# A change to a kernel

A Trainium2 kernel in Tile. Each change is traced through the code before it is run; then its result is given, and at the end why.

## The inputs

From the reference program:

~~~python
D_MODEL = 1024
BATCH = 1
SEQ = 128
DEPTH = 2
DEC_BATCH = 1
DEC_SEQ = 1024
PAST_LEN = 128
GRID_W = 64
HEAD_DIM = 64
N_ATT_HEADS = 4
ATT_WIDTH = N_ATT_HEADS * 2 * HEAD_DIM
N_FOURIER_GROUPS = 4
FOURIER_GROUP_DIM = 64
FOURIER_WIDTH = N_FOURIER_GROUPS * FOURIER_GROUP_DIM
N_GMLP_HEADS = 4
GMLP_HEAD_DIM = 64
GMLP_WIDTH = N_GMLP_HEADS * GMLP_HEAD_DIM
CHUNK = 128
MIX_WIDTH = ATT_WIDTH + FOURIER_WIDTH + GMLP_WIDTH
IN_WIDTH = 4 * ATT_WIDTH + 2 * FOURIER_WIDTH + 3 * GMLP_WIDTH
ROPE_THETA = 10000.0
DEEPNORM_ALPHA = (2.0 * DEPTH) ** 0.25
DEEPNORM_BETA = (8.0 * DEPTH) ** -0.25
LN_EPS = 1e-5
RMS_EPS = 1e-5
BLOCK_Q = 128
kernel_name = 'hybrid_diffattn_fnet_gmlp_flow_step'
_drawn_inputs = setup_inputs
def setup_inputs(seed: int = 0) -> dict:
    key = jax.random.key(seed)
    ks = jax.random.split(key, 20)
    f32 = jnp.float32
    def nrm(k, shape, s):
        return jax.random.normal(k, shape, f32) * s
    return {
        'x_prompt': nrm(ks[0], (BATCH, SEQ, D_MODEL), 1.0),
        'x_sample': nrm(ks[1], (DEC_BATCH, DEC_SEQ, D_MODEL), 1.0),
        'c': nrm(ks[2], (DEC_BATCH, D_MODEL), 1.0),
        'cache_k': nrm(ks[3], (DEC_BATCH, DEPTH, N_ATT_HEADS, PAST_LEN, 2 * HEAD_DIM), 1.0),
        'cache_v': nrm(ks[4], (DEC_BATCH, DEPTH, N_ATT_HEADS, PAST_LEN, 2 * HEAD_DIM), 1.0),
        'c_ctx': nrm(ks[5], (D_MODEL,), 1.0),
        'w_ada': nrm(ks[6], (DEPTH, D_MODEL, 3 * D_MODEL), D_MODEL ** -0.5),
        'b_ada': nrm(ks[7], (DEPTH, 3 * D_MODEL), 0.02),
        'w_in': nrm(ks[8], (DEPTH, D_MODEL, IN_WIDTH), D_MODEL ** -0.5),
        'w_out': nrm(ks[9], (DEPTH, MIX_WIDTH, D_MODEL), DEEPNORM_BETA * MIX_WIDTH ** -0.5),
        'lam_q1': nrm(ks[10], (DEPTH, HEAD_DIM), 0.1),
        'lam_k1': nrm(ks[11], (DEPTH, HEAD_DIM), 0.1),
        'lam_q2': nrm(ks[12], (DEPTH, HEAD_DIM), 0.1),
        'lam_k2': nrm(ks[13], (DEPTH, HEAD_DIM), 0.1),
        'subln_w': 1.0 + nrm(ks[14], (DEPTH, 2 * HEAD_DIM), 0.02),
        'fourier_w': nrm(ks[15], (DEPTH, N_FOURIER_GROUPS, FOURIER_GROUP_DIM, FOURIER_GROUP_DIM), FOURIER_GROUP_DIM ** -0.5),
        'gmlp_ws': nrm(ks[16], (DEPTH, N_GMLP_HEADS, CHUNK, CHUNK), CHUNK ** -0.5),
        'gmlp_bs': nrm(ks[17], (DEPTH, N_GMLP_HEADS, CHUNK), 0.02),
        'ln_g': 1.0 + nrm(ks[18], (DEPTH, D_MODEL), 0.02),
        'ln_b': nrm(ks[19], (DEPTH, D_MODEL), 0.02),
    }
def setup_inputs(seed=0):
    import zlib
    import numpy as np
    out = dict(_drawn_inputs(seed))
    spreads = {}
    factors = {'cache_k': 6.319,
     'cache_v': 5.984,
     'lam_q1': 8.0,
     'lam_k1': 8.0,
     'lam_q2': 5.034,
     'lam_k2': 4.164,
     'subln_w': 8.0,
     'gmlp_bs': 8.0}
    for name, (base, spread) in spreads.items():
        noise = np.random.default_rng([zlib.crc32(name.encode()), seed]).standard_normal(out[name].shape)
        drawn = base * np.exp(spread * noise) if base else spread * noise
        out[name] = __import__('jax').numpy.asarray(drawn.astype(out[name].dtype))
    for name, factor in factors.items():
        out[name] = (out[name] * factor).astype(out[name].dtype)
    return out
~~~

## The kernel

This version passes the check below. Parts that the changes do not touch are left out, as marked.

~~~python
import math
from contextlib import ExitStack
import numpy as np
import concourse.bass as bass
import concourse.tile as tile
from concourse import mybir
from concourse._compat import with_exitstack
F32 = mybir.dt.float32
F32R = mybir.dt.float32r
AF = mybir.ActivationFunctionType
ALU = mybir.AluOpType
AX = mybir.AxisListType
D = 1024
L = 2
H = 4
SEQ_S = 1024
SEQ_P = 128
NT = 9
TOK = 1152
CH = 384
KT = 8
ALPHA = (2.0 * L) ** 0.25
LN_EPS = 1e-5
# ... lines 24 to 40 stand in the diff
    cp = ctx.enter_context(tc.tile_pool(name="cp", bufs=1))
    hp = ctx.enter_context(tc.tile_pool(name="hp", bufs=1))
    wp = ctx.enter_context(tc.tile_pool(name="wp", bufs=3))
    bp = ctx.enter_context(tc.tile_pool(name="bp", bufs=1))
    st = ctx.enter_context(tc.tile_pool(name="st", bufs=4))
    ps = ctx.enter_context(tc.tile_pool(name="ps", bufs=1, space=bass.MemoryType.PSUM))
    dr = ctx.enter_context(tc.tile_pool(name="dr", bufs=1, space=bass.MemoryType.DRAM))
    def psS(shape=(128, 3, 512), name="S"):
        return ps.tile(list(shape), F32, name=name, tag="S", bufs=2)
    def psM(shape=(128, 512), name="mm"):
        return ps.tile(list(shape), F32, name=name, tag="mm", bufs=2)
    def tW(shape, name="w", dt=F32R):
        return wp.tile(list(shape), dt, name=name, tag="W", bufs=3)
    def tX(shape, name="x", dt=F32):
        tag = X_TAGS.get(name, "X")
        return wp.tile(list(shape), dt, name=name, tag=tag, bufs=X_BUFS[tag])
    def tB(tag, shape, name, dt=F32R):
        return bp.tile(list(shape), dt, name=name, tag=tag, bufs=2)
    def tR(shape=(128, TOK), name="r", dt=F32):
        return bp.tile(list(shape), dt, name=name, tag="R", bufs=3)
    def tP(shape=(128, TOK), name="p", dt=F32):
        return bp.tile(list(shape), dt, name=name, tag="P", bufs=3)
    def tA(shape=(128, 2, NT, 256), name="a", dt=F32R):
        return bp.tile(list(shape), dt, name=name, tag="A", bufs=1)
    def small(shape, name, bufs=3, dt=F32):
        return st.tile(list(shape), dt, name=name, tag=name, bufs=bufs)
    cs = cp.tile([128, 256], F32, name="cs")
    sp.dma_start(cs, cst[:, 0:256])
    ident, onesm = cs[:, 0:128], cs[:, 128:256]
    rp = cp.tile([128, 2, SEQ_S], F32, name="rp")
    epsr = cp.tile([128, 1], F32, name="epsr")
    halfn = cp.tile([128, 1], F32, name="halfn")
    dve.memset(epsr, RMS_EPS)
    dve.memset(halfn, -0.5)
    sel2 = cp.tile([128, 2, 2], F32, name="sel2")
    dve.memset(sel2, 0.0)
# ... lines 77 to 82 stand in the diff
    mix_d = [dr.tile([128, NT, 6, 128], F32, name=f"mix_{l}") for l in range(L)]
# ... lines 84 to 111 stand in the diff
        return ba
    def mods_finish(l, part, acc, ba):
        for n in range(2):
            dve.tensor_tensor(ba[:, n * 512:(n + 1) * 512], acc[n], ba[:, n * 512:(n + 1) * 512], op=ALU.add)
        if part == 2:
            sp.dma_start(gate_d[l], ba)
            return
        pt = psM((128, KT, 2), "modt")
        for kt in range(KT):
            pe.transpose(pt[:, kt, :], ba[:, kt * 128:(kt + 1) * 128], ident[0:2, 0:2])
        if part == 1:
# ... lines 123 to 171 stand in the diff
        for i in range(2):
            dve.bn_stats(bs[:, i], src[:, i * 512:(i + 1) * 512])
        mv = small([128, 2], "mv")
        dve.bn_aggr(mv, bs)
        rs = small([128, 2], "rs")
        dve.tensor_scalar(rs[:, 0:1], mv[:, 1:2], LN_EPS, None, op0=ALU.add)
        pool.tensor_tensor(rs[:, 1:2], rs[:, 0:1], halfn, op=ALU.pow)
        return mv[:, 0:1], rs[:, 1:2]
    def normalize(dst, src, on_act=False):
        mu, rstd = norm_stats(src)
        if on_act:
            nb = small([128, 1], "nb")
            dve.scalar_tensor_tensor(nb, mu, -1.0, rstd, op0=ALU.mult, op1=ALU.mult)
            act.activation(dst, src, AF.Identity, bias=nb, scale=rstd)
# ... lines 186 to 194 stand in the diff
        for c in range(3):
            Hc[c] = hp.tile([128, 2, KT, CH], F32R, name=f"H{c}", tag=f"H{c}", bufs=1)
    def make_h(l, t, xn):
        cnd = 1 if t == 8 else 0
        c, o = t // 3, (t % 3) * 128
        for half in range(2):
            ks = slice(half * 4, half * 4 + 4)
            h32 = tX([128, 4, 128], "h32")
            pt = psS((128, 4, 128), "xt")
            for j in range(4):
                kt = half * 4 + j
                pe.transpose(pt[:, j, :], xn[:, kt * 128:(kt + 1) * 128], ident)
            for j in range(4):
                kt = half * 4 + j
                sc, sh = modT[l][:, 1, kt, cnd:cnd + 1], modT[l][:, 0, kt, cnd:cnd + 1]
                if half == 0 or l:
                    act.activation(h32[:, j], pt[:, j], AF.Identity, bias=sh, scale=sc)
                else:
                    dve.tensor_scalar(h32[:, j], pt[:, j], sc, sh, op0=ALU.mult, op1=ALU.add)
# ... lines 214 to 240 stand in the diff
        z = psM((128, len(ts), 256), "zt")
        for i, t in enumerate(ts):
# ... lines 243 to 253 stand in the diff
        act.activation(tmp, tmp, AF.Ln, bias=1.0)
        act.activation(tmp, tmp, AF.Exp, scale=-1.0)
        dve.tensor_tensor(dst, z, tmp, op=ALU.mult)
    def rotate(z, c, scale, dst, prompt):
        n = CH if c < 2 else 256
        zz = tX([128, CH], "zz")
        sh = tX([128, CH], "sh")
        act.activation(zz, z, AF.Copy, scale=scale)
        if c == 2:
            act.activation(prompt, zz[:, 256:384], AF.Copy)
        sl = slice(c * CH, c * CH + n)
# ... lines 265 to 275 left out
    class KUnit:
        def __init__(self, l, h):
            self.u = (l, U_K + h)
            self.l, self.h = l, h
        def begin(self):
            K = self.K = tB("K", [128, 2, TOK], "K")
            kp = self.kp = small([128, 128], "kp", 2)
            kc = tX([128, 128], "kc")
            sp.dma_start(kc, ckT[self.l, self.h])
            split_k(K, slice(SEQ_S, TOK), kc)
            res["k", self.l, self.h] = K, kp
        def chunk(self, c, z):
            r = rotate(z, c, 1.0, None, self.kp)
            split_k(self.K, slice(c * CH, c * CH + r.shape[1]), r)
            if c == 2:
                sp.dma_start(new_k[self.l, self.h], self.kp)
    class QUnit:
        def __init__(self, l, h):
            self.u = (l, U_Q + h)
            self.key = ("q", l, h)
        def begin(self):
            self.r, self.p = tR(name="qr"), small([128, 128], "qp", 2)
            res[self.key] = self.r, self.p
        def chunk(self, c, z):
            rotate(z, c, 0.125, self.r, self.p)
    class VUnit:
        def __init__(self, l, h):
            self.u = (l, U_V + h)
            self.l, self.h = l, h
        def begin(self):
            V = self.V = tB("V", [128, 2, NT, 128], "V")
            self.vp = small([128, 128], "vp", 2)
            vc = tX([128, 128], "vc")
            sp.dma_start(vc, cv[self.l, self.h])
            act.activation(V[:, 0, 8], vc, AF.Copy)
# ... lines 311 to 319 stand in the diff
            n = 3 if c < 2 else 2
            sl = slice(3 * c, 3 * c + n)
            act.activation(V[:, 0, sl], pt[:, :n], AF.Copy)
            if c == 2:
                act.activation(self.vp, pt[:, 2], AF.Copy)
                sp.dma_start(new_v[self.l, self.h], self.vp)
            dve.tensor_tensor(V[:, 1, sl], pt[:, :n], f(V[:, 0, sl]), op=ALU.subtract)
    class GUnit:
        def __init__(self, l, u, key):
            self.u = (l, u)
            self.key = key
        def begin(self):
            self.gs = res[self.key] = tR(name="gs")
        def chunk(self, c, z):
            silu_to(self.gs[:, c * CH:(c + 1) * CH], z, tX([128, CH], "gt"))
    finished = set()
# ... lines 336 to 360 stand in the diff
        def fill(self, ns):
            self.debt += ns
            while self.gens and self.debt > 0:
                try:
# ... lines 365 to 373 stand in the diff
            self.debt = 0.0
    def softmax_diff(l, p1, p2, zz, name):
# ... lines 376 to 385 stand in the diff
        act.activation(m, ms, AF.Identity, bias=epsr)
        act.activation(sq[:, :n], m, AF.Ln)
        act.activation(sq[:, :n], sq[:, :n], AF.Exp, scale=-0.5)
        pool.tensor_tensor(m, m, sq[:, :n], op=ALU.mult)
        pool.tensor_tensor(m, m, sq[:, :n], op=ALU.mult)
        pool.tensor_tensor(gs[:, sl], gs[:, sl], sq[:, :n], op=ALU.mult)
        dve.scalar_tensor_tensor(gs[:, sl], m, 3.0, gs[:, sl], op0=ALU.subtract, op1=ALU.mult)
    class Head:
# ... lines 394 to 398 left out
        def pack(self, p):
            qr, qs = self.qr, slice(p * 256, p * 256 + 256)
            Q = self.Q = tX([128, 3, 256], "Q", F32R)
# ... lines 402 to 404 left out
            act.activation(Q[0:64, 1], qr[64:128, qs], AF.Copy)
            pool.tensor_tensor(Q[0:64, 2], qr[0:64, qs], f(Q[0:64, 0]), op=ALU.subtract)
            pool.tensor_tensor(Q[64:128, 2], qr[64:128, qs], f(Q[64:128, 1]), op=ALU.subtract)
            return Q
        def score(self, Q, i, m, zz):
            S, K = psS(), self.K
            ql = slice((i % 2) * 128, (i % 2) * 128 + 128)
            r = slice(64 * m, 64 * m + 64)
# ... lines 413 to 418 stand in the diff
            dve.tensor_reduce(nm, S[:, :, :CH], axis=AX.XY, op=ALU.max, negate=True)
            P = tP(name="P")
            act.activation(P.rearrange("p (c k) -> p c k", c=3), S[:, :, :CH], AF.Exp, bias=nm,
                           accum_out=zz[:, m:m + 1])
            return P
        def transpose(self, i, a):
            if i % 2 == 0:
                self.A = tA()
            T = psS((128, 3, 4, 128), "T")
            ql = slice((i % 2) * 128, (i % 2) * 128 + 128)
            for kt in range(NT):
                pe.transpose(T[:, kt // 3, kt % 3, :], a[:, kt * 128:(kt + 1) * 128], ident)
            hi = self.A[:, 0, :, ql].rearrange("p (c k) q -> p c k q", c=3)
            lo = self.A[:, 1, :, ql].rearrange("p (c k) q -> p c k q", c=3)
            act.activation(hi, T[:, :, 0:3], AF.Copy)
            dve.tensor_tensor(lo, T[:, :, 0:3], f(hi), op=ALU.subtract)
        def values(self, p):
            pv = psS((128, 2, 256), "pv")
            for kt in range(NT):
# ... lines 438 to 472 stand in the diff
        done = None
        side = Stream()
        for n in range(8 * H + 2):
# ... lines 476 to 482 stand in the diff
                    Q = Qn
# ... lines 484 to 511 stand in the diff
                    th.transpose(ti, ta)
# ... lines 513 to 520 stand in the diff
                turn = hd, i, p1
    TG = [[0, 1], [2, 3], [4, 5], [6, 7], [8]]
    def local_u(l):
        ug = res["u", l] = tB("V", [128, NT, 256], "ug", F32)
        w = load_w256(l, U_U)
        for ts in TG:
            z = yield from mm_tok(w, ts)
            act.activation(ug[:, ts[0]:ts[-1] + 1], z, AF.Copy)
        w = load_w256(l, U_GM)
        for ts in TG:
            z = yield from mm_tok(w, ts)
            t = tX([128, 2, 256], "gmt")[:, :len(ts)]
            g = tX([128, 2, 256], "gmg")[:, :len(ts)]
            silu_to(g, z, t)
            sl = ug[:, ts[0]:ts[-1] + 1]
            pool.tensor_tensor(sl, sl, g, op=ALU.mult)
    def local_vm(l):
        vm = res["vm", l] = tB("K", [128, NT, 256], "vm", F32)
        w = load_w256(l, U_VM)
        for ts in TG:
# ... lines 541 to 553 left out
            for i in range(n):
                sl = v[:, i // H, (i % H) * 64:(i % H) * 64 + 64]
                dve.tensor_scalar(sl, sl, mv[:, i, 0:1], rs[:, i:i + 1], op0=ALU.subtract, op1=ALU.mult)
    def local_f(l):
        ff = [tX((128, 4, 256), "ff") for _ in range(2)]
        fp = small([128, 1, 256], "fp", 1)
        res["f", l] = ff, fp
        w = load_w256(l, U_F)
        for ts in TG:
            z = yield from mm_tok(w, ts)
            t = ts[0] % 4
            act.activation(fp if ts[0] == 8 else ff[ts[0] // 4][:, t:t + 2], z, AF.Copy)
# ... lines 566 to 595 left out
    def split(hi, lo, src, eng=None):
        act.activation(hi, src, AF.Copy)
        (eng or pool).tensor_tensor(lo, src, f(hi), op=ALU.subtract)
# ... lines 599 to 601 left out
        bd = tX([128, 2, 128], "bd")
        pool.memset(bd, 0.0)
        pw = psS((128, 2, 64), "pw")
        bds = tX([128, 2, 128], "bds")
# ... lines 606 to 611 left out
        bdr = tX([128, 2, 2, 128], "bdr", F32R)
# ... lines 613 to 621 left out
    def local_fourier(l):
# ... lines 623 to 627 left out
        bdr, fo = [], []
# ... lines 629 to 640 left out
        dftp = tX((128, 256), "dftp")
        sp.dma_start(dftp, cst[:, 512:768])
        for j in range(2):
# ... lines 644 to 683 left out
            vs = tX((128, 2, 256), "vs")
# ... lines 685 to 691 left out
    def load_w_out(l):
        wo = {}
        def load(kt, hi, lo):
            raw = tX((128, D), "woraw")
# ... lines 696 to 698 left out
        for kt, tg in ((0, "V"), (1, "K")):
# ... lines 700 to 704 left out
        for i, kt in enumerate((2, 3, 6)):
# ... lines 706 to 708 left out
        t = tB("V", [128, 2, D], "wob")
        load(7, t[:, 0], t[:, 1])
        ta = tA((128, 4, D), "woa")
        for i, kt in enumerate((4, 5)):
            load(kt, ta[:, 2 * i], ta[:, 2 * i + 1])
        return wo
    MIX = (0, 1, 2, 3, 6, 7, 4, 5)
    def out_proj(l, wo):
# ... lines 717 to 729 stand in the diff
            sp.dma_start(x, x1_d[t] if l else (xp if t == 8 else xs[t * 128:(t + 1) * 128]))
            mx = tW((128, 2, KT, 128), "mx")
            split(mx[:, 0, 0:6], mx[:, 1, 0:6], mr, dve if t == 8 else pool)
            for j in range(2):
                split(mx[:, 0, 6 + j], mx[:, 1, 6 + j], F[j][:, t * 128:(t + 1) * 128])
            r = tX((128, D), "rr")
            for n in range(2):
                z = psM((128, 512), "y")
                ns = slice(n * 512, (n + 1) * 512)
                i = 0
                for k, kt in enumerate(MIX):
                    for a, b in PASSES:
                        pe.matmul(z, lhsT=mx[:, a, k, :], rhs=wo[kt][b][:, ns], start=i == 0, stop=i == 23)
# ... lines 743 to 750 stand in the diff
            if l + 1 < L:
                sp.dma_start(x1_d[t], r)
                normalize(x, r, on_act=True)
# ... lines 754 to 779 stand in the diff
        post = Stream(local_gmlp(l))
        fill.gens.append(Units([GUnit(l, U_GF + j, ("gf", l, j)) for j in range(2)]).gen(range(2)))
        fill.fill(1000)
        four = None
        while fill.gens:
            post.fill(700)
            fill.fill(1500)
        post.drain()
        four = Stream(local_fourier(l))
        four.drain()
# ... lines 790 to 795 left out
def _constants():
# ... lines 797 to 810 left out
    rope = np.zeros((128, 2, SEQ_S), np.float32)
# ... lines 812 to 815 left out
        rope[p, 0] = np.cos(ang)
        rope[p, 1] = np.sin(ang) * (1 if half else -1)
# ... lines 818 to 825 left out
    dft = dft.astype(np.float32)
    d = dft.reshape(2, 2, 2, 128, 512).transpose(0, 1, 3, 2, 4).reshape(2, 2, 128, 1024)
    return cst, rope, d
def kernel(**inputs):
    import concourse.bacc as bacc
    from concourse.bass_utils import run_bass_kernel_spmd
    a = {k: np.asarray(v) for k, v in inputs.items()}
    cst, rope, dft = _constants()
# ... lines 834 to 840 stand in the diff
        "w_out": a["w_out"],
# ... lines 842 to 848 stand in the diff
        "ln_g": a["ln_g"],
        "ln_b": a["ln_b"],
        "cst": cst,
        "rope": rope,
        "dft": dft,
    }
    outs = {"y_s": (SEQ_S, D), "y_p": (SEQ_P, D), "new_k": (L, H, 128, SEQ_P), "new_v": (L, H, SEQ_P, 128)}
    arrays = {f"in_{k}_dram": np.ascontiguousarray(v) for k, v in arrays.items()}
# ... lines 857 to 865 left out
~~~

## The check

Each version is built for the chip and then run in the instruction-level simulator with its race detector on. The run must end, and the outputs must be finite and agree with the reference within bounds. A version can fail by a data race, a semaphore race, a deadlock, NaN or inf, wrong values, a read of memory that it has not written, or a refusal by the build. The simulator fills memory that was never written with NaN and refuses most reads of bytes that still belong to an earlier tile. Tile gives a tile its slot at its first write; tiles of one tag take their slots in the order in which the code first writes them, while other ready work may be reordered; a deadlock over slots is found when the kernel is built.

## Change 1, to the kernel above

~~~diff
--- before.py
+++ after.py
@@ -24,17 +24,28 @@
 RMS_EPS = 1e-5
 LAM_INIT = [0.8 - 0.6 * math.exp(-0.3 * l) for l in range(L)]
 SWAP = [k ^ 16 for k in range(32)]
+PACE = 2
+SHARE = [1, 1, 1, 1]
 EARLY, LATE = 200, 0
-FILL = [1700, 1700, 1700, 3800]
+MODS_POOL = (1, 5)
+MHEAD = 2
+MFILL = 500
+START_X = (1, 2, 0, 1, 1, 1, 1, 2)
+START_W = (0, 0, 1, 2, 0, 0, 0, 0)
+H_POOL = ()
+AFF = 3
+NACT = ()
+NEARLY = 6
+FILL = [1500, 1500, 1700, 3000]
 U_Q, U_K, U_V, U_G, U_F, U_GF, U_U, U_VM, U_GM = 0, 4, 8, 12, 16, 18, 20, 22, 24
-X_TAGS = {"wr": ("wraw", "woraw", "wada", "tabr", "mr"), "z": ("zz", "sh", "gt", "vT", "h32", "gmt", "gmg", "fot", "vs", "bd", "pqp", "ws", "kc", "vc"), "Q": ("Q", "bdr", "wsr"),
-          "sq": ("sq", "wft", "dftp", "msq", "bds")}
+X_TAGS = {"wr": ("wraw", "woraw", "wada", "tabr", "mr", "ba"), "z": ("zz", "sh", "gt", "vT", "gmt", "gmg", "fot", "vs", "bd", "pqp", "ws", "kc", "vc", "Pp", "modacc"), "Q": ("Q", "bdr", "wsr", "h32"),
+          "sq": ("sq", "wft", "dftp", "msq", "bds", "cb")}
 X_BUFS = {"wr": 2, "z": 3, "Q": 2, "sq": 3, "X": 2}
 X_TAGS = {n: t for t, names in X_TAGS.items() for n in names}
 def f(ap):
     return ap.bitcast(F32)
 @with_exitstack
-def backbone_step(ctx, tc, xs, xp, cT, w_ada, b_ada, w_in, w_out, ckT, cv, lamv, sub, wf, wsT, bsT,
+def backbone_step(ctx, tc, xs, xp, cT, w_ada, b_ada, w_in, w_out, ckT, cv, lamv, wf, wsT, bsT,
                   ln_g, ln_b, cst, rope, dft, y_s, y_p, new_k, new_v):
     nc = tc.nc
     pe, dve, act, pool, sp = nc.tensor, nc.vector, nc.scalar, nc.gpsimd, nc.sync
@@ -77,6 +88,7 @@
     for c in range(2):
         dve.memset(sel2[:, c, c:c + 1], 1.0)
     csil = cp.tile([128, KT, 2], F32, name="csil")
+    cb = tX([128, 34], "cb")
     modT = [cp.tile([128, 2, KT, 2], F32, name=f"modT{l}") for l in range(L)]
     gate_d = dr.tile([L, 2, D], F32, name="gate_d")
     x1_d = [dr.tile([128, D], F32, name=f"x1_{t}") for t in range(NT)]
@@ -84,28 +96,27 @@
     neglam = cp.tile([128, L], F32, name="neglam")
     subs = cp.tile([128, L], F32, name="subs")
     def silu_c():
-        c_in = tX([128, KT * 2], "zz")
-        sp.dma_start(c_in, cT)
+        sp.dma_start(cb, cT)
+        c_in = cb[:, 0:16]
         e = tX([128, KT * 2], "gt")
         t = act.activation(e, c_in, AF.Tanh, scale=0.5)
         with tc.issue_after(t.ins):
             act.preload_act_table_set("natural_log_exp_and_others")
         dve.tensor_scalar(e, e, 0.5, 0.5, op0=ALU.mult, op1=ALU.add)
-        dve.tensor_tensor(csil.rearrange("p k c -> p (k c)"), c_in, e, op=ALU.mult)
+        c2 = csil.rearrange("p k c -> p (k c)")
+        dve.tensor_tensor(c2, c_in, e, op=ALU.mult)
     def small_consts():
-        lt = tX([128, 512], "lamt")
+        lt = tB("K", [128, 512], "lamt", F32)
         sp.dma_start(lt, lamv.partition_broadcast(128))
-        pr = tX([128, 256], "lamp")
+        pr = tB("V", [128, 256], "lamp", F32)
         dve.tensor_tensor(pr, lt[:, 0:256], lt[:, 256:512], op=ALU.mult)
         s = tX([128, 4], "gt")
         dve.tensor_reduce(s, pr.rearrange("p (a d) -> p a d", a=4), axis=AX.X, op=ALU.add)
         act.activation(s, s, AF.Exp)
-        sb = tX([128, L], "zz")
-        sp.dma_start(sb, sub)
         for l in range(L):
             dve.scalar_tensor_tensor(neglam[:, l:l + 1], s[:, L + l:L + l + 1], -LAM_INIT[l], s[:, l:l + 1],
                                      op0=ALU.add, op1=ALU.subtract)
-            dve.tensor_scalar(subs[:, l:l + 1], sb[:, l:l + 1], -0.5 * (1.0 - LAM_INIT[l]), None, op0=ALU.mult)
+            dve.tensor_scalar(subs[:, l:l + 1], cb[:, 32 + l:33 + l], -0.5 * (1.0 - LAM_INIT[l]), None, op0=ALU.mult)
     def mods_bias(l, part):
         ba = tX([2, D], "ba")
         sp.dma_start(ba, b_ada[l, part * D:(part + 1) * D].partition_broadcast(2))
@@ -123,49 +134,27 @@
             dve.tensor_scalar(modT[l][:, 1], pt, 1.0, None, op0=ALU.add)
         else:
             dve.tensor_copy(modT[l][:, 0], pt)
-    def mods_first():
-        ba = {part: mods_bias(0, part) for part in (1, 0)}
-        acc = {1: [psM((2, 512), "macc") for _ in range(2)]}
-        am = psS((2, 2, 512), "macc")
-        acc[0] = [am[:, 0], am[:, 1]]
-        x0 = []
-        for part, tags in ((1, "AVV"), (0, "KKWW")):
-            src, kt = {}, 0
-            for tg in tags:
-                n = 4 if tg == "A" else 2
-                t = (tA((128, n, D), "wa", F32) if tg == "A" else tW((128, n, D), "wa", F32) if tg == "W"
-                     else tB(tg, (128, n, D), "wa", F32))
-                for i in range(0, n, 2):
-                    k2 = kt + i
-                    sp.dma_start(t[:, i:i + 2], w_ada[0, k2 * 128:(k2 + 2) * 128, part * D:(part + 1) * D]
-                                 .rearrange("(k p) n -> p k n", p=128))
-                    src[k2], src[k2 + 1] = t[:, i], t[:, i + 1]
-                kt += n
-            for kt in range(KT):
-                for n in range(2):
-                    pe.matmul(acc[part][n], lhsT=csil[:, kt, :], rhs=src[kt][:, n * 512:(n + 1) * 512],
-                              start=kt == 0, stop=kt == KT - 1)
-            mods_finish(0, part, acc[part], ba[part])
-            if part == 1:
-                x0 = [load_x0(t) for t in range(3)]
-        return x0
     def mods(l, part):
         acc = [tX([128, D], "macc") for _ in range(2)]
         for kt in range(KT):
             w = tX([128, D], "wada")
             sp.dma_start(w, w_ada[l, kt * 128:(kt + 1) * 128, part * D:(part + 1) * D])
             for c in range(2):
-                with tc.high_priority(offset=-LATE):
-                    if kt == 0:
-                        dve.tensor_scalar(acc[c], w, csil[:, kt, c:c + 1], None, op0=ALU.mult)
-                    else:
-                        dve.scalar_tensor_tensor(acc[c], w, csil[:, kt, c:c + 1], acc[c], op0=ALU.mult, op1=ALU.add)
+                k = csil[:, kt, c:c + 1]
+                if kt == 0:
+                    dve.tensor_scalar(acc[c], w, k, None, op0=ALU.mult)
+                elif c == 1 and kt in MODS_POOL:
+                    act.activation(w, w, AF.Copy, scale=k)
+                    pool.tensor_tensor(acc[c], acc[c], w, op=ALU.add)
+                else:
+                    dve.scalar_tensor_tensor(acc[c], w, k, acc[c], op0=ALU.mult, op1=ALU.add)
             yield 1000
-        mres = psM((2, 512), "mres"), psM((2, 512), "mres")
+        ba = mods_bias(l, part)
+        mres = psS((2, 2, 512), "mres")
         for n in range(2):
             for c in range(2):
-                pe.matmul(mres[n], lhsT=sel2[:, c], rhs=acc[c][:, n * 512:(n + 1) * 512], start=c == 0, stop=c == 1)
-        mods_finish(l, part, mres, mods_bias(l, part))
+                pe.matmul(mres[:, n], lhsT=sel2[:, c], rhs=acc[c][:, n * 512:(n + 1) * 512], start=c == 0, stop=c == 1)
+        mods_finish(l, part, [mres[:, n] for n in range(2)], ba)
         yield 1000
     def norm_stats(src):
         bs = small([128, 2, 6], "bns")
@@ -186,9 +175,11 @@
         else:
             dve.tensor_scalar(dst, src, mu, rstd, op0=ALU.subtract, op1=ALU.mult)
     def load_x0(t):
-        xn = (tR if t % 2 else tP)((128, D), "x0")
+        if t in (5, 6, 8):
+            xn = tX((128, D), "x0") if t == 5 else tB("K" if t == 6 else "V", (128, D), "x0", F32)
+        else:
+            xn = (tR if t % 2 else tP)((128, D), "x0")
         sp.dma_start(xn, xp if t == 8 else xs[t * 128:(t + 1) * 128])
-        normalize(xn, xn)
         return xn
     Hc = {}
     def new_h():
@@ -214,27 +205,114 @@
             hi, lo = Hc[c][:, 0, ks, o:o + 128], Hc[c][:, 1, ks, o:o + 128]
             act.activation(hi, h32, AF.Copy)
             pool.tensor_tensor(lo, h32, f(hi), op=ALU.subtract)
-    def load_unit(l, u, hi, lo):
-        raw = tX([128, KT, 128], "wraw")
+    def make_h_pair(l, c, kp, xs3):
+        h32 = tX([128, 2, CH], "h32")
+        if c == 1 and kp % 2 == 0:
+            pts = [psM((128, CH), "xt") for _ in range(2)]
+        else:
+            pt = psS((128, 2, 512), "xt")
+            pts = [pt[:, 0, :CH], pt[:, 1, :CH]]
+        for j in range(2):
+            kt = 2 * kp + j
+            pt = pts[j]
+            for i, xn in enumerate(xs3):
+                pe.transpose(pt[:, i * 128:(i + 1) * 128], xn[:, kt * 128:(kt + 1) * 128], ident)
+            for cnd, sl in ((0, slice(0, 256 if c == 2 else CH)), (1, slice(256, CH))):
+                if cnd == 0 or c == 2:
+                    sc, sh = modT[l][:, 1, kt, cnd:cnd + 1], modT[l][:, 0, kt, cnd:cnd + 1]
+                    if j and c >= AFF:
+                        dve.tensor_scalar(h32[:, j, sl], pt[:, sl], sc, sh, op0=ALU.mult, op1=ALU.add)
+                    else:
+                        act.activation(h32[:, j, sl], pt[:, sl], AF.Identity, bias=sh, scale=sc)
+        ks = slice(2 * kp, 2 * kp + 2)
+        hi, lo = Hc[c][:, 0, ks], Hc[c][:, 1, ks]
+        act.activation(hi, h32, AF.Copy)
+        (pool if c * 4 + kp in H_POOL else dve).tensor_tensor(lo, h32, f(hi), op=ALU.subtract)
+    def start(proj):
+        raw = [hp.tile([128, 3, KT, 256], F32, name="wa", tag=f"H{c}", bufs=1) for c in (1, 2)]
+        raw.append(tA((128, 2, KT, 256), "wa", F32))
+        raw = [r[:, i] for r in raw for i in range(r.shape[1])]
+        xn = []
+        Hc[0] = hp.tile([128, 2, KT, CH], F32R, name="H0", tag="H0", bufs=1)
+        z = psS(name="z")
+        def project(q):
+            for kt in (2 * q, 2 * q + 1):
+                for i in range(3):
+                    for n, (a, b) in enumerate(((0, 0), (0, 1), (1, 0))):
+                        pe.matmul(z[:, i, :CH], lhsT=proj.w[i][:, a, kt, :], rhs=Hc[0][:, b, kt, :],
+                                  start=kt == 0 and n == 0, stop=kt == KT - 1 and n == 2)
+        for q in range(4):
+            cols = slice(q * 256, q * 256 + 256)
+            for part in (1, 0):
+                b = 2 * q + 1 - part
+                w = raw[b]
+                sp.dma_start(w, w_ada[0, :, part * D + q * 256:part * D + q * 256 + 256].rearrange("(k p) n -> p k n", p=128))
+                if b == 3:
+                    small_consts()
+                for _ in range(START_X[b]):
+                    xn.append(load_x0(len(xn)))
+                    if len(xn) <= NEARLY:
+                        normalize(xn[-1], xn[-1], on_act=len(xn) in NACT)
+                for _ in range(START_W[b]):
+                    proj.load_to(proj.loaded, "wraw2" if proj.loaded else "wraw")
+                acc = psM((2, 256), "macc")
+                for kt in range(KT):
+                    pe.matmul(acc, lhsT=csil[:, kt, :], rhs=w[:, kt], start=kt == 0, stop=kt == KT - 1)
+                sb = tX([2, 256], "modacc")
+                act.activation(sb, acc, AF.Copy)
+                pt = psM((128, 2, 2), "modt")
+                for j in range(2):
+                    pe.transpose(pt[:, j], sb[:, j * 128:(j + 1) * 128], ident[0:2, 0:2])
+                bias = cb[:, 16 + part * KT + 2 * q:18 + part * KT + 2 * q].unsqueeze(2).to_broadcast([128, 2, 2])
+                dve.scalar_tensor_tensor(modT[0][:, part, 2 * q:2 * q + 2], pt, float(part), bias,
+                                         op0=ALU.add, op1=ALU.add)
+            make_h_pair(0, 0, q, xn[:3])
+            if q:
+                project(q - 1)
+                proj.units[q - 1].begin()
+        project(3)
+        sp.dma_start(rp, rope)
+        for c in (1, 2):
+            Hc[c] = hp.tile([128, 2, KT, CH], F32R, name=f"H{c}", tag=f"H{c}", bufs=1)
+        late = []
+        for i in range(NEARLY, 6):
+            normalize(xn[i], xn[i], on_act=i + 1 in NACT)
+        for kp in range(4):
+            make_h_pair(0, 1, kp, xn[3:6])
+            if kp < 3:
+                late.append(proj.units[kp].chunk(0, z[:, kp, :CH]))
+        for g in late:
+            if g:
+                g()
+        for _ in proj.gen(range(0, 3), together=True, chunks=(1,)):
+            pass
+        for i in range(max(NEARLY, 6), 9):
+            normalize(xn[i], xn[i], on_act=i + 1 in NACT)
+        for kp in range(4):
+            make_h_pair(0, 2, kp, xn[6:9])
+    def load_unit(l, u, hi, lo, eng=pool, name="wraw"):
+        raw = tX([128, KT, 128], name)
         sp.dma_start(raw, w_in[l, u].rearrange("p (k m) -> p k m", k=KT))
         act.activation(hi, raw, AF.Copy)
-        pool.tensor_tensor(lo, raw, f(hi), op=ALU.subtract)
-    def load_w128(l, u):
+        eng.tensor_tensor(lo, raw, f(hi), op=ALU.subtract)
+    def load_w128(l, u, name="wraw"):
         w = tW([128, 2, KT, 128], "w128")
-        load_unit(l, u, w[:, 0], w[:, 1])
+        load_unit(l, u, w[:, 0], w[:, 1], name=name)
         return w
     def load_w256(l, u):
         whi, wlo = tW([128, KT, 256], "whi"), tW([128, KT, 256], "wlo")
         for j in range(2):
-            load_unit(l, u + j, whi[:, :, j * 128:(j + 1) * 128], wlo[:, :, j * 128:(j + 1) * 128])
+            load_unit(l, u + j, whi[:, :, j * 128:(j + 1) * 128], wlo[:, :, j * 128:(j + 1) * 128], dve if j else pool)
         return whi, wlo
-    def mm_dims(w, c):
+    def mm_dims(w, c, late=None):
         z = psM((128, CH), "z")
         n = 0
         for kt in range(KT):
             for a, b in ((0, 0), (0, 1), (1, 0)):
                 pe.matmul(z, lhsT=w[:, a, kt, :], rhs=Hc[c][:, b, kt, :], start=n == 0, stop=n == 23)
                 n += 1
+            if kt == 3 and late:
+                late()
             yield 486
         return z
     def mm_tok(w, ts):
@@ -243,11 +321,16 @@
             c, o = t // 3, (t % 3) * 128
             n = 0
             for kt in range(KT):
-                for a, b in ((0, 0), (0, 1), (1, 0)):
+                for a in range(2):
                     pe.matmul(z[:, i, :], lhsT=Hc[c][:, a, kt, o:o + 128],
-                              rhs=w[b][:, kt, :], start=n == 0, stop=n == 23)
+                              rhs=w[0][:, kt, :], start=n == 0, stop=False)
                     n += 1
-                yield 327
+                yield 218
+            for kt in range(KT):
+                pe.matmul(z[:, i, :], lhsT=Hc[c][:, 0, kt, o:o + 128],
+                          rhs=w[1][:, kt, :], start=False, stop=kt == KT - 1)
+                if kt % 2:
+                    yield 218
         return z
     def silu_to(dst, z, tmp):
         act.activation(tmp, z, AF.Exp, scale=-1.0)
@@ -311,9 +394,11 @@
             pool.tensor_tensor(V[:, 1, 8], vc, f(V[:, 0, 8]), op=ALU.subtract)
             res["v", self.l, self.h] = V, self.vp
         def chunk(self, c, z):
-            V = self.V
             vT = tX([128, CH], "vT")
             act.activation(vT, z, AF.Copy)
+            return lambda: self.turn(c, vT)
+        def turn(self, c, vT):
+            V = self.V
             pt = psM((128, 3, 128), "vt")
             for j in range(3):
                 pe.transpose(pt[:, j], vT[:, j * 128:(j + 1) * 128], ident)
@@ -336,25 +421,30 @@
     class Units:
         def __init__(self, units):
             self.units, self.w, self.loaded = units, {}, 0
-        def load_to(self, i):
+        def load_to(self, i, name="wraw"):
             while self.loaded <= min(i, len(self.units) - 1):
-                self.w[self.loaded] = load_w128(*self.units[self.loaded].u)
+                self.w[self.loaded] = load_w128(*self.units[self.loaded].u, name)
                 self.loaded += 1
-        def gen(self, which, together=False):
+        def gen(self, which, together=False, chunks=(0, 1, 2)):
+            late = None
             for g in ([which] if together else [[i] for i in which]):
                 self.load_to(g[-1])
-                for i in g:
-                    self.units[i].begin()
-                for c in range(3):
+                if chunks[0] == 0:
                     for i in g:
-                        z = yield from mm_dims(self.w[i], c)
-                        self.units[i].chunk(c, z)
-                        if c == 0 and i == g[0]:
+                        self.units[i].begin()
+                for c in chunks:
+                    for i in g:
+                        z = yield from mm_dims(self.w[i], c, late)
+                        with tc.high_priority(offset=LATE):
+                            late = self.units[i].chunk(c, z)
+                        if c == chunks[0] and i == g[0]:
                             self.load_to(g[-1] + 1)
                         yield 0
-                for i in g:
+                for i in g if chunks[-1] == 2 else ():
                     del self.w[i]
                     finished.add(self.units[i].u)
+            if late:
+                late()
     class Stream:
         def __init__(self, *gens):
             self.gens, self.debt = list(gens), 0.0
@@ -365,9 +455,11 @@
                     self.debt -= next(self.gens[0])
                 except StopIteration:
                     self.gens.pop(0)
+            if not self.gens:
+                self.debt = 0.0
         def until(self, *units):
             while self.gens and not finished.issuperset(units):
-                self.debt = min(self.debt, 0.0)
+                self.debt = 0.0
                 self.fill(1)
         def drain(self):
             self.fill(float("inf"))
@@ -376,10 +468,12 @@
         rz = small([128, 2], "rz")
         dve.reciprocal(rz, zz)
         pool.tensor_scalar(p2, p2, rz[:, 1:2], neglam[:, l:l + 1], op0=ALU.mult, op1=ALU.mult)
-        dve.scalar_tensor_tensor(p1, p1, rz[:, 0:1], p2, op0=ALU.mult, op1=ALU.add)
-    def finish_o(l, o, ms, n, gs, sl):
+        return dve.scalar_tensor_tensor(p1, p1, rz[:, 0:1], p2, op0=ALU.mult, op1=ALU.add)
+    def square_o(o, n):
         sq = tX([128, 256], "sq")
         act.activation(sq[:, :n], o, AF.Square)
+        return sq
+    def finish_o(l, o, ms, sq, n, gs, sl):
         pe.matmul(ms, lhsT=onesm, rhs=sq[:, :n], start=True, stop=True)
         dve.scalar_tensor_tensor(gs[:, sl], o, subs[:, l:l + 1], gs[:, sl], op0=ALU.mult, op1=ALU.mult)
         m = tX([128, 256], "msq")[:, :n]
@@ -413,6 +507,7 @@
             for n in range(3):
                 pe.matmul(S[:, n, :CH], lhsT=Q[:, m, ql], rhs=K[:, m, n * CH:(n + 1) * CH],
                           start=True, stop=False)
+            for n in range(3):
                 pe.matmul(S[:, n, :CH], lhsT=Q[r, 2, ql], rhs=K[r, m, n * CH:(n + 1) * CH],
                           start=False, stop=True)
             nm = small([128, 1], "nm", 4)
@@ -438,35 +533,34 @@
                 for e, (a, b) in enumerate(((0, 0), (0, 1), (1, 0))):
                     pe.matmul(pv[:, 0, :], lhsT=self.V[:, a, kt, :], rhs=self.A[:, b, kt, :],
                               start=kt == 0 and e == 0, stop=kt == 8 and e == 2)
-            finish_o(self.l, pv[:, 0, :], pv[:, 1, :], 256, self.gs, slice(p * 256, (p + 1) * 256))
+            sq = square_o(pv[:, 0], 256)
+            return lambda: finish_o(self.l, pv[:, 0], pv[:, 1], sq, 256, self.gs, slice(p * 256, (p + 1) * 256))
         def store(self):
             sp.dma_start(mix_d[self.l][:, :, self.h, :], self.gs.rearrange("p (t k) -> p t k", t=NT))
         def prompt(self):
             l = self.l
             nm = small([128, 2], "nmp", 2)
             zz = small([128, 2], "zzp", 2)
-            P = self.qp, self.kp
-            S = [None, None]
+            P = tX([128, 2, 128], "Pp")
             for m in range(2):
-                S[m] = psM((128, 128), "sp")
+                S = psM((128, 128), "sp")
                 r = slice(64 * m, 64 * m + 64)
-                pe.matmul(S[m], lhsT=self.qp[r, :], rhs=self.kp[r, :], start=True, stop=True)
-                dve.tensor_reduce(nm[:, m:m + 1], S[m], axis=AX.X, op=ALU.max, negate=True)
-                if m == 0:
-                    yield 1
-            for m in range(2):
-                act.activation(P[m], S[m], AF.Exp, bias=nm[:, m:m + 1], accum_out=zz[:, m:m + 1])
-            yield 1
-            softmax_diff(l, P[0], P[1], zz, "p")
+                pe.matmul(S, lhsT=self.qp[r, :], rhs=self.kp[r, :], start=True, stop=True)
+                dve.tensor_reduce(nm[:, m:m + 1], S, axis=AX.X, op=ALU.max, negate=True)
+                act.activation(P[:, m], S, AF.Exp, bias=nm[:, m:m + 1], accum_out=zz[:, m:m + 1])
+                yield 0.5 * PACE
+            softmax_diff(l, P[:, 0], P[:, 1], zz, "p")
+            yield 0.5 * PACE
             pt = psM((128, 128), "atp")
-            pe.transpose(pt, P[0], ident)
-            aT = P[1]
+            pe.transpose(pt, P[:, 0], ident)
+            aT = self.qp
             act.activation(aT, pt, AF.Copy)
-            yield 1
+            yield 0.5 * PACE
             pv = psM((128, 2, 128), "pvp")
             pe.matmul(pv[:, 0], lhsT=self.vp, rhs=aT, start=True, stop=True)
-            finish_o(l, pv[:, 0], pv[:, 1], 128, self.gs, slice(SEQ_S, TOK))
-    STEPS = 28
+            sq = square_o(pv[:, 0], 128)
+            yield 0.5 * PACE
+            finish_o(l, pv[:, 0], pv[:, 1], sq, 128, self.gs, slice(SEQ_S, TOK))
     def attention(l, fill):
         hd = Qn = None
         turn = None
@@ -476,7 +570,7 @@
             h, i = min(n // 8, H - 1), n % 8
             if n < 8 * H:
                 if i == 0:
-                    fill.until((l, U_K + h), (l, U_Q + h))
+                    fill.until((l, U_K + h), (l, U_Q + h), (l, U_V + h))
                     hd = Head(l, h)
                     Qn = hd.pack(0)
                 if i % 2 == 0:
@@ -484,28 +578,34 @@
                 zz = small([128, 2], "zz2", 4)
                 with tc.high_priority(offset=EARLY):
                     p1 = hd.score(Q, i, 0, zz)
-                side.fill(1)
-                yield h
+                with tc.high_priority(offset=EARLY):
+                    side.fill(1)
+                yield h, 0
                 with tc.high_priority(offset=EARLY):
                     p2 = hd.score(Q, i, 1, zz)
                 if i % 2 == 0 and i < 6:
                     Qn = hd.pack(i // 2 + 1)
-                side.fill(1)
-                yield h
+                with tc.high_priority(offset=EARLY):
+                    side.fill(1)
+                yield h, 1
             if done:
                 if done[1] == 0:
-                    fill.until((l, U_V + done[0].h), (l, U_G + done[0].h))
+                    fill.until((l, U_G + done[0].h))
                     done[0].begin_values()
                 with tc.high_priority(offset=EARLY):
-                    done[0].values(done[1])
+                    finish = done[0].values(done[1])
+                with tc.high_priority(offset=EARLY):
+                    side.fill(1)
+                yield h, 2
+                with tc.high_priority(offset=EARLY):
+                    finish()
                 if done[1] == 0:
                     side.gens.append(done[0].prompt())
                 if done[1] == 3:
-                    side.drain()
+                    with tc.high_priority(offset=EARLY):
+                        side.drain()
                     done[0].store()
                 done = None
-                side.fill(1)
-                yield h
             if turn:
                 th, ti, ta = turn
                 with tc.high_priority(offset=EARLY):
@@ -513,8 +613,9 @@
                 if ti % 2 == 1:
                     done = th, ti // 2
                 turn = None
-                side.fill(1)
-                yield h
+                with tc.high_priority(offset=EARLY):
+                    side.fill(1)
+                yield h, 3
             if n < 8 * H:
                 with tc.high_priority(offset=EARLY):
                     softmax_diff(l, p1, p2, zz, "s")
@@ -717,13 +818,13 @@
         gate = tR((128, D), "gate")
         ln = tB("K", [128, 2, D], "ln", F32)
         lng, lnb = ln[:, 0], ln[:, 1]
-        sp.dma_start(gate, gate_d[l, 1:2, :].partition_broadcast(128))
+        sp.dma_start(gate, gate_d[l, 0:1, :].partition_broadcast(128))
         sp.dma_start(lng, ln_g[l:l + 1].partition_broadcast(128))
         sp.dma_start(lnb, ln_b[l:l + 1].partition_broadcast(128))
         F = [res.pop(("F", l, j)) for j in range(2)]
         if l + 1 < L:
             new_h()
-        for t in (8, 0, 1, 2, 3, 4, 5, 6, 7):
+        for t in (0, 1, 2, 3, 4, 5, 8, 6, 7):
             mr = tX((128, 6, 128), "mr")
             sp.dma_start(mr, mix_d[l][:, t])
             x = tP((128, D), "xr")
@@ -743,8 +844,9 @@
                         i += 1
                 dve.tensor_tensor(r[:, ns], z, gate[:, ns], op=ALU.mult)
                 dve.scalar_tensor_tensor(r[:, ns], x[:, ns], ALPHA, r[:, ns], op0=ALU.mult, op1=ALU.add)
-            if t == 8:
-                sp.dma_start(gate, gate_d[l, 0:1, :].partition_broadcast(128))
+            if t in (5, 8):
+                c = 1 if t == 5 else 0
+                sp.dma_start(gate, gate_d[l, c:c + 1, :].partition_broadcast(128))
             normalize(r, r, on_act=True)
             pool.tensor_tensor(r, r, lng, op=ALU.mult)
             dve.tensor_tensor(r, r, lnb, op=ALU.add)
@@ -754,26 +856,26 @@
                 make_h(l + 1, t, x)
             else:
                 sp.dma_start(y_p if t == 8 else y_s[t * 128:(t + 1) * 128], r)
-    silu_c()
-    new_h()
-    x0 = mods_first()
-    for t in range(NT):
-        make_h(0, t, x0[t] if t < 3 else load_x0(t))
-        if t == 2:
-            small_consts()
-            sp.dma_start(rp, rope)
-    for l in range(L):
+    def projection(l):
         units = []
         for h in range(H):
-            units += [KUnit(l, h), QUnit(l, h), VUnit(l, h), GUnit(l, U_G + h, ("g", l, h))]
-        proj = Units(units)
-        fill = Stream(proj.gen(range(0, 3), together=True), proj.gen(range(3, 4 * H)),
-                      local_u(l), local_vm(l), local_f(l))
+            units += [KUnit(l, h), VUnit(l, h), QUnit(l, h), GUnit(l, U_G + h, ("g", l, h))]
+        return Units(units)
+    silu_c()
+    proj = projection(0)
+    start(proj)
+    for l in range(L):
+        if l:
+            proj = projection(l)
+        fill = Stream(proj.gen(range(0, 3), together=True, chunks=(0, 1, 2) if l else (2,)), proj.gen(range(3, 4 * H)),
+                      local_vm(l), local_u(l), local_f(l))
         extra = [mods(l, 2)] + ([mods(l + 1, 0), mods(l + 1, 1)] if l + 1 < L else [])
         extra = Stream(*extra)
-        for h in attention(l, fill):
-            fill.fill(FILL[h])
-            extra.fill(300)
+        with tc.manual_schedule(engines={mybir.EngineType.PE}):
+            for n, (h, step) in enumerate(attention(l, fill)):
+                fill.fill(FILL[h] * SHARE[step])
+                if h >= MHEAD:
+                    extra.fill(MFILL)
         extra.drain()
         fill.drain()
         wo = load_w_out(l)
@@ -834,7 +936,8 @@
     arrays = {
         "xs": a["x_sample"][0],
         "xp": a["x_prompt"][0],
-        "cT": np.stack([a["c"][0], a["c_ctx"]], -1).reshape(KT, 128, 2).transpose(1, 0, 2).reshape(128, 16),
+        "cT": np.concatenate([np.stack([a["c"][0], a["c_ctx"]], -1).reshape(KT, 128, 2).transpose(1, 0, 2)
+                              .reshape(128, 16), a["b_ada"][0, :2 * D].reshape(16, 128).T, a["subln_w"].T], 1),
         "w_ada": a["w_ada"],
         "b_ada": a["b_ada"].reshape(L, 1, 3 * D)[:, 0],
         "w_in": a["w_in"].reshape(L, KT, 128, 26, 128).transpose(0, 3, 2, 1, 4).reshape(L, 26, 128, 1024),
@@ -842,7 +945,6 @@
         "ckT": a["cache_k"][0].transpose(0, 1, 3, 2),
         "cv": a["cache_v"][0],
         "lamv": np.concatenate([a[n].reshape(-1) for n in ("lam_q1", "lam_q2", "lam_k1", "lam_k2")]).reshape(1, 512),
-        "sub": a["subln_w"].T,
         "wf": a["fourier_w"].reshape(L, 2, 128, 64),
         "wsT": a["gmlp_ws"].transpose(0, 3, 1, 2),
         "bsT": a["gmlp_bs"].transpose(0, 2, 1),
~~~

### Trace

1. Hunks in order.
- Constants: `PACE=2`, `MODS_POOL`, `START_X`, `START_W`, `NEARLY=6`, `AFF=3`. Tags: `ba` moves to "wr" (2 slots), `h32` to "Q" (2), `Pp` and `modacc` to "z" (3), `cb` to "sq" (3).
- `cb` [128,34] holds c, the layer-0 bias and subln. `lamt` and `lamp` move to tags K and V.
- `mods_first` is removed. `mods` gains an act and pool path, and `mres` moves to tag S.
- `load_x0`: tile 5 on X, 6 on K, 8 on V, without normalize.
- New `make_h_pair` and `start`. Raw w_ada tiles sit on H1, H2 and A; `z` sits on S; the name `wraw2` falls to tag X.
- `mm_dims` gains `late`. `mm_tok` reorders its passes. `VUnit.chunk` returns a deferred `turn`.
- `Units.gen` gains `chunks`. `Stream` resets its debt.
- `finish_o` is split into `square_o` and a deferred rest. The `score` loop is split. `prompt` uses `Pp` and yields.
- `attention` has new yields and waits. `out_proj` has a new tile order.
- The main loop puts PE under `tc.manual_schedule`. The unit order becomes K, V, Q, G. The host arrays change.

2. Space. `wa` on H1 and H2 is 3·8·256·4 = 24576 bytes, equal to H's 2·8·384·4. `wa` on A is 16384, below 18432. `h32` [128,2,384] is 3072 bytes, equal to Q's 3·256·4. `ba` at 4096 fits "wr". `Pp` (1024) and `modacc` (1024) are below `zz` (1536). No SBUF tag grows. PSUM stays at 2×3 + 2×1 = 8 banks.

3. `cb` indices. The host columns are 0:16 c, 16:32 bias, 32:34 subln. For part 1, q=3, the slice is `16+8+6 : 18+8+6` = 30:32, which is bias rows 14 and 15, the scale for kt 6 and 7. `float(part)` supplies the +1. `silu_c` writes `cb` before `start` reads it.

4. Slots in `start`. `raw` has 3+3+2 = 8 entries and b runs 1−part+2q = 0..7. Does `load_x0(9)` occur? The sum is 1+2+0+1+1+1+1+2 = 9, giving tiles 0..8. Tag P holds 0, 2, 4. Tag R holds 1, 3, 7. X holds 5, K holds 6, V holds 8.
- X: `wraw2` is taken twice at b=3 and freed after the split. x5 follows at b=5.
- K: `lamt` at b=3, x6 at b=6. The K tile is first written in `units[0].begin()` at q=1, before x6, and `lamt` is dead by then, so at most two tiles are live.
- V: `lamp`, then V (begin at q=2), then x8 at b=7, which takes `lamp`'s slot.
- R: `qr` is first written at `chunk(0)` for kp=2 in the c=1 loop. x1 was last read in `make_h_pair(0,0,3)`, so that slot is free.
- W: three `w128` tiles fill 3 slots.

5. Does `load_to(g[-1]+1)` in `gen(..., chunks=(1,))` deadlock? After unit 0, chunk 1, `load_to(3)` asks for a fourth W slot. Units 0 to 2 stay live until their chunk-2 matmuls, which need `Hc[2]`. The write is `act.activation(hi, raw, AF.Copy)`, which waits for w0's release. The old `gen` had the same shape: a load at c=0 with w0 read until c=2. It closes because Tile gives the slot at first write and reorders other ready work, provided no same-tag order blocks it. The raw tile holds one "wr" slot meanwhile. The next "wr" user is the load of unit 4, after chunk 2, so nothing on the path to `Hc[2]` needs that tag.

6. PSUM in `start`. `z` holds one S slot from `project(0)` until the chunks at c=1. `xt` rotates through the other slot and is freed by act reads. Each `z[:, i]` is its own bank, so the three open groups do not clear each other's bits. At c=1, kp=0, two "mm" tiles are taken, and the earlier `macc` and `modt` are dead. The deferred `turn` takes "mm" after the loop. `vT` holds a "z" slot from kp=1. At kp=2, `rotate` takes `zz` and `sh`, giving three live tiles if unit 0's are freed. Lines 265 to 275 are left out, so further tiles there cannot be counted.

7. `mm_dims` with `late`. Tag "mm" has 2 slots. The Q unit's `z` is open at kt=3 and `turn` takes `vt`, the second slot. The V unit's `z` was freed by the copy into `vT`. In `prompt`, `S` is consumed before each yield and `atp` likewise. `pvp`, however, stays live across `yield 0.5 * PACE` until the reads that follow the ms matmul in `finish_o`.

8. Can three "mm" tiles be needed under the fixed PE order? Each yield returns 1.0, so each `side.fill(1)` advances exactly one segment. Counting for one head:
- The prompt is appended at n=8h+3, after `finish()`. The fill before `yield h,3` runs segment 1.
- n+4 runs segments 2 and 3 at yields 0 and 1, and segment 4 at yield 3.
- n+5, yield 0, runs segment 5, which writes `pvp`. `fill.fill` then runs, and segment 6 comes at yield 1.

A fill can stop in the middle of `mm_dims`, so one `z` may be open when `pvp` is written, which makes 2 slots. During the next fill there are two cases. If that `z` passes kt=3 with a pending `turn`, `vt` needs a third slot while `z` is open and `pvp` waits for a later PE matmul. If instead `z` completes, the next `z` takes its slot safely.

9. Does a `turn` land in that window? A chunk costs 8×486 = 3888. The Stream debt is reset to 0 by `until`, which runs until Q of head h is finished.
- At n=8h, i=0, `until` stops at the first yield after `finished.add`, inside G's first kt when the fill lags.
- Head 0: the yields at n=0 (2), n=1 (3) and n=2 (3) give 12000 units, against G's 11664. At n=3, yields 0 and 1 add 3000, so G is done. Yields 2 and 3, three yields at n=4 and yield 0 at n=5 bring the total to 16 × 1500 = 24000. G plus K1 is 23328, so the window ends in V1's first chunk, where `late` is None.
- Each `gen` group keeps `late` across units. Turns fire at kt=3 of V c1, V c2 and Q c0.
- Head 0 has 26 yields before n=8, or 39000, against 46656 for four units, so `until` resynchronises.
- Head 1 has 28 yields per head. Before the window it has n=8 (3), n=9 (4), n=10 (3), n=11 (4) and n=12 (3), which is 17 yields, or 25500. The window covers about 25500 to 27000. At n=11, G is already finished, so there is no extra run. With `until`'s first kt of 486 added, the position is about 26000 to 27500 plus an overshoot below 486.
- V2 c0 spans 23328 to 27216. V c1's kt=3 ends at 27216 + 1944 = 29160, beyond the window. In the window `z` completes and the next `z` reuses its slot.
- Head 2: 17 × 1700 = 28900, plus 486, gives about 29386 at the window's start. The turn at 29160 has fired before it, since the fill stops only once the debt is spent. The window ends near 31100 to 31570, and the next turn is at 31104 + 1944 = 33048, outside it.
- Head 3 has no V units left. `mm_tok` holds a single `zt`.

10. S slots across `yield h, 2`. `pv` stays live until `finish()`. `mres` from `extra` takes the other slot and is freed by vector adds that need only `ba`. `ba` needs a "wr" slot, and a pending weight prefetch holds at most one. `acc` on X holds both slots while `local_f` wants `ff` on X. `extra` needs 27 steps of 1000 at 500 per yield, with about 56 yields for h≥2, so it ends at about yield 54. The fill during head 3 supplies about 32 × 3000 = 96000. After G3, `local_vm` and two passes of `local_u` cost 9×(8×218+4×218) = 23544 each, about 82000 with G3. `local_f` therefore starts near yield 26 to 28 of head 3, almost exactly as `mods(1,1)` ends. If `ff` is first written while both `acc` tiles are live, it waits for the `mres` matmuls later in PE order. The second `zt` still has a slot, but a third would block PE. `extra` ends at global yield 54, which is yield 26 of head 3. `local_f` starts at about 82300/3000, or yield 27. The order holds, by about one yield.

11. `out_proj`. The gate is row 0 for t=0..5, row 1 for t=8, and row 0 again for 6 and 7. In `mods`, the act overwrite of `w` at c=1 follows the c=0 read, and Tile orders the two.

12. Forecast. No fault is certain. The riskiest places are `pvp` held across a yield and the X tag shared by `acc` and `ff` under the fixed PE order. Both close only through the pacing constants `FILL` and `MFILL`, by narrow margins. A pass is expected, and a slot deadlock at build is the main alternative.

Verdict before the run: it passes the check (chance of passing: 57 in 100).

### Result

The version passed the check.

## Why change 1 passed

A near version read memory that it had not written, or went out of bounds:

~~~text
RuntimeError: Attempt to read data for psum tensor xt_183 (id: 6) accessed memory that's partially uninitialized
~~~

From that version to this one (the hunks that bear on the fault; 16 others are left out):

~~~diff
--- before.py
+++ after.py
@@ -29,8 +29,7 @@
 EARLY, LATE = 200, 0
 MODS_POOL = (1, 5)
-MSTART = 0
-MFILL = 300
-HELD = (4000, 6000, 3800)
-START_X = (1, 1, 1, 0, 1, 1, 1, 3)
+MHEAD = 2
+MFILL = 500
+START_X = (1, 2, 0, 1, 1, 1, 1, 2)
 START_W = (0, 0, 1, 2, 0, 0, 0, 0)
 H_POOL = ()
~~~

The tightest place is the first `make_h_pair(0, 0, q, xn[:3])` in `start`. It transposes once per tile present, `for i, xn in enumerate(xs3)`, into `pt[:, i * 128:(i + 1) * 128]`. The following `act.activation(h32[:, j, sl], pt[:, sl], ...)` always reads `slice(0, CH)`, 384 columns, for c = 0. The rule comes from the code: three tiles must be in `xn` before the first call, and a short slice `xn[:3]` raises nothing in Python.

At q = 0 only b = 0 and b = 1 have run. `START_X = (1, 2, 0, 1, 1, 1, 1, 2)` loads 1 + 2 = 3 tiles by then, so all 384 columns are written.

The near version's `(1, 1, 1, 0, 1, 1, 1, 3)` also sums to 9 but loads 1 + 1 = 2 by then. Columns 256:384 of the PSUM tile `xt` are never written, which matches "partially uninitialized" for `xt_183`. That is likely the q = 0 tile, since three tiles are present from q = 1. On a chip, stale PSUM would enter `Hc[0]` for kt 0 and 1 of the third token tile (not run).

The trace in hindsight. No single step decided it. Step 4 checked the total of `START_X` (9) and never the running count of 3 at q = 0, where the near version broke.

Step 10 miscounts. "about 32 × 3000 = 96000": head 3 has 30 yields, 90000. "about 56 yields": 58. "global yield 54, which is yield 26": the 27th step runs at yield 53, yield 25 of head 3. "by about one yield": `ff` is first written after 5232 more, near yield 29.

Step 9 counts 486 twice for heads 1 and 2: `until` leaves that first kt as a debt of -485, which the next `fill` pays. The windows run from about 25500 to 27000 and from 28900 to 30600, plus the overshoot. In head 1 the window therefore ends at V2 c0's last kt, before the next `z` is opened. Its conclusion stands, since no turn falls in either window.

Step 6 rested on left-out lines of `rotate`, step 10 on those of `local_vm`, and step 5 on the old `gen` and assumed reordering. The build settles the slot doubts of steps 5, 6 and 8 to 10: no deadlock.

To carry over. When a pacing table spreads loads into a list across a loop, check the running count at the first consumer, not only the total. A short slice such as `xn[:3]` drives fewer writes while a fixed-width read still covers the whole tile.
